# A change to a kernel

A Trainium2 kernel in Tile for eight cores. Each change is traced through the code before it is run; then its result is given, and at the end why.

## The inputs

From the reference program:

~~~python
D_MODEL = 2048
BATCH = 1
SEQ = 256
DEPTH = 2
HEAD_DIM = 128
ATTN_WIDTH = D_MODEL // 2
N_Q_HEADS = ATTN_WIDTH // HEAD_DIM
N_KV_HEADS = max(1, N_Q_HEADS // 4)
GQA_GROUP = N_Q_HEADS // N_KV_HEADS
KV_WIDTH = N_KV_HEADS * HEAD_DIM
WINDOW = 128
BLOCK = 128
GMLP_WIDTH = D_MODEL - ATTN_WIDTH
GMLP_HEAD_DIM = 128
N_GMLP_HEADS = GMLP_WIDTH // GMLP_HEAD_DIM
CHUNK = 128
IN_WIDTH = ATTN_WIDTH + 2 * KV_WIDTH + 2 * GMLP_WIDTH
D_FF = 5632
CONV_WIDTH = 3
ROPE_THETA = 10000.0
EPS = 1e-6
MASK_VALUE = -1e30
kernel_name = "hybrid_window_gqa_sgu_convffn_encoder"
_drawn_inputs = setup_float32
def setup_float32(seed: int = 0) -> dict:
    key = jax.random.key(0)
    ks = jax.random.split(key, 20)
    f32 = jnp.float32
    nrm = lambda k, shape, scale: jax.random.normal(k, shape, f32) * scale
    res_scale = (2.0 * DEPTH) ** -0.5
    return {
        "x": jax.random.normal(ks[0], (BATCH, SEQ, D_MODEL), f32),
        "norm1_g": 1.0 + nrm(ks[1], (DEPTH, D_MODEL), 0.02),
        "w_in": nrm(ks[2], (DEPTH, D_MODEL, IN_WIDTH), D_MODEL ** -0.5),
        "q_norm_g": 1.0 + nrm(ks[3], (DEPTH, HEAD_DIM), 0.02),
        "k_norm_g": 1.0 + nrm(ks[4], (DEPTH, HEAD_DIM), 0.02),
        "sink": nrm(ks[5], (DEPTH, N_Q_HEADS), 0.5),
        "sgu_ln_g": 1.0 + nrm(ks[6], (DEPTH, GMLP_WIDTH), 0.02),
        "sgu_ln_b": nrm(ks[7], (DEPTH, GMLP_WIDTH), 0.02),
        "w_s": nrm(ks[8], (DEPTH, N_GMLP_HEADS, CHUNK, CHUNK), 0.5 * CHUNK ** -0.5),
        "b_s": 1.0 + nrm(ks[9], (DEPTH, N_GMLP_HEADS, CHUNK), 0.02),
        "attn_out_g": 1.0 + nrm(ks[10], (DEPTH, ATTN_WIDTH), 0.02),
        "sgu_out_g": 1.0 + nrm(ks[11], (DEPTH, GMLP_WIDTH), 0.02),
        "w_o": nrm(ks[12], (DEPTH, D_MODEL, D_MODEL), D_MODEL ** -0.5 * res_scale),
        "norm2_g": 1.0 + nrm(ks[13], (DEPTH, D_MODEL), 0.02),
        "w_up": nrm(ks[14], (DEPTH, D_MODEL, 2 * D_FF), D_MODEL ** -0.5),
        "conv_w": nrm(ks[15], (DEPTH, CONV_WIDTH, 2 * D_FF), CONV_WIDTH ** -0.5),
        "conv_b": nrm(ks[16], (DEPTH, 2 * D_FF), 0.01),
        "w_down": nrm(ks[17], (DEPTH, D_FF, D_MODEL), D_FF ** -0.5 * res_scale),
    }
def setup_float32(seed=0):
    import zlib
    import numpy as np
    out = dict(_drawn_inputs(seed))
    spreads = {}
    factors = {'norm1_g': 3.239,
     'q_norm_g': 8.0,
     'k_norm_g': 8.0,
     'sink': 8.0,
     'sgu_ln_g': 8.0,
     'sgu_ln_b': 8.0,
     'b_s': 7.399,
     'attn_out_g': 6.052,
     'sgu_out_g': 6.297,
     'norm2_g': 5.563,
     'conv_b': 8.0}
    for name, (base, spread) in spreads.items():
        noise = np.random.default_rng([zlib.crc32(name.encode()), seed]).standard_normal(out[name].shape)
        drawn = base * np.exp(spread * noise) if base else spread * noise
        out[name] = __import__('jax').numpy.asarray(drawn.astype(out[name].dtype))
    for name, factor in factors.items():
        out[name] = (out[name] * factor).astype(out[name].dtype)
    return out
def setup_inputs():
    return {k: jnp.asarray(v).astype(jnp.bfloat16) for k, v in setup_float32(0).items()}
~~~

## The kernel

This version passes the check below. Parts that the changes do not touch are left out, as marked.

~~~python
import contextlib
import numpy as np
import ml_dtypes
import concourse.bass as bass
import concourse.tile as tile
from concourse import mybir
BF = mybir.dt.bfloat16
HF = mybir.dt.float16
F32 = mybir.dt.float32
AF = mybir.ActivationFunctionType
OP = mybir.AluOpType
AX = mybir.AxisListType
GROUPS = [list(range(8))]
EPS = 1e-6
ALL = ("core_a", "core_b", "hbm")
WINDOW = 3
D, S, DEPTH, HD, FF, FSH = 2048, 256, 2, 128, 5632, 704
# ... lines 18 to 30 left out
def _tables():
# ... lines 32 to 35 left out
    ss = np.concatenate([-s, s], 1)
    tab = np.stack([cc, ss], 1).reshape(2, 128, 2, HD).transpose(1, 2, 0, 3)
# ... lines 38 to 44 left out
class _Plan:
# ... lines 46 to 51 left out
    def op(self, eng, dur, fn, r=(), w=(), banks=(), lat=None, at=0, aset=None, dma=0):
        i = len(self.ops)
        deps = {}
        def add(j, strict=True):
            if j is not None and j != i:
                deps[j] = deps.get(j, False) or strict
        for k in r:
            add(self.writer.get(k))
        for k in w:
            add(self.writer.get(k))
            for j in self.readers.get(k, ()):
                add(j)
        for b in banks:
            for j in b["prev"]:
                add(j)
            if eng == "T" and b["pe"] is not None:
                add(b["pe"], False)
            if eng == "T":
                b["pe"] = i
            b["ops"].append(i)
        for k in r:
            self.readers.setdefault(k, []).append(i)
        for k in w:
            self.writer[k] = i
            self.readers[k] = []
        self.ops.append((eng, dur, fn, deps, self.AFTER[eng] if lat is None else lat, at, aset, dma, self.boost))
        return i
    def bank(self, n):
        b = {"prev": list(self.tenant[n]["ops"]) if n in self.tenant else [], "pe": None, "ops": []}
        if n in self.tenant and not b["prev"]:
            b["prev"] = self.tenant[n]["prev"]
        self.tenant[n] = b
        return b
    def emit(self):
# ... lines 86 to 102 left out
        while len(order) < n:
# ... lines 104 to 114 left out
            eng, dur, fn, deps, lat, _, need, dma, _ = self.ops[i]
# ... lines 116 to 133 left out
def kernel(tc, ins, outs):
    E = mybir.EngineType
    with contextlib.ExitStack() as st:
        st.enter_context(tc.manual_schedule(engines={E.PE, E.Pool, E.SP, E.DVE, E.Activation}))
        _Kernel(tc, ins, outs, st).run()
class _Kernel:
    def __init__(self, tc, ins, outs, st):
        self.tc, self.ins, self.outs, self.nc = tc, ins, outs, tc.nc
        nc = tc.nc
        self.V, self.A, self.T, self.G, self.Q = nc.vector, nc.scalar, nc.tensor, nc.gpsimd, nc.sync
        self.pid = nc.partition_id()
        self.cst = st.enter_context(tc.tile_pool(name="cst", bufs=1))
        self.wp = st.enter_context(tc.tile_pool(name="w", bufs=1))
        self.wk = st.enter_context(tc.tile_pool(name="wk", bufs=1))
        self.ps = st.enter_context(tc.tile_pool(name="ps", bufs=1, space=bass.MemoryType.PSUM))
        self.recent = []
        self.P = _Plan()
# ... lines 151 to 158 stand in the diff
        return self.P.op("A", dur, lambda: self.A.activation(*a, **k), r, w, banks, aset=aset)
    def mm(self, dur, r, w, fn, banks, at=0):
        return self.P.op("T", dur, fn, r, w, banks, at=at)
    def tiny(self, name, n=1):
        return self.cst.tile([128, n], F32, name=name, tag=name)
    def load(self, out, in_):
        return self.Q.dma_start(out=out, in_=in_)
    def dep(self, inst, on):
        self.tc.add_manual_dep(inst.ins, on.ins.name,
                               mybir.DependencyInfo(mybir.DependencyClass.Sync, mybir.DependencyReason.DATA),
                               reason="pace the weight stream")
    def weight(self, out, in_, paced=True):
        d = self.load(out, in_)
# ... lines 172 to 175 left out
    def win_pieces(self, l):
        pid = self.pid
        t = self.wp.tile([128, 16, 448], BF, name="win", tag="win")
        src = self.ins["w_in"][l].rearrange("(k p) c -> p k c", p=128)
# ... lines 180 to 185 left out
    def wo_pieces(self, l):
        t = self.wp.tile([128, 16, 256], BF, name="wo", tag="wo")
        src = self.ins["w_o"][l].rearrange("(k p) c -> p k c", p=128)
        return t, [(t[:, k:k + 4, :], src[:, k:k + 4, :]) for k in (8, 12, 0, 4)]
    def wu_pieces(self, l):
        pid = self.pid
        t = self.wp.tile([128, 16, 1408], BF, name="wu", tag="wu", bufs=2)
        src = self.ins["w_up"][l].rearrange("(k p) c -> p k c", p=128)
# ... lines 194 to 202 left out
    def wd_pieces(self, l):
        t = self.wd_tile()
        src = self.ins["w_down"][l]
        return t, [(t[:n, m, :], src[m * 128:m * 128 + n, :]) for m, n in enumerate((128, 128, 128, 128, 128, 64))]
    def start(self):
        nc, cst, V, T, A, G, P = self.nc, self.cst, self.V, self.T, self.A, self.G, self.P
        ins, pid = self.ins, self.pid
        f_np, b_np = _tables()
        f_d, b_d = nc.inline_tensor(f_np, name="tab_f"), nc.inline_tensor(b_np, name="tab_b")
        xin = self.wd_tile()[:, 0:2, :]
        tf = cst.tile([128, 128], F32, name="tf")
        tab = cst.tile([128, 512], F32, name="tab")
        tb = cst.tile([128, 128], BF, name="tb")
        mask = cst.tile([128, 512], BF, name="mask")
        rowa = cst.tile([18, 128], BF, name="rowa")
        self.load(tb[:], b_d[:, 0:128])
        self.load(rowa[0:16, :], ins["norm1_g"][0:1, :].rearrange("l (a c) -> (l a) c", a=16))
        self.load(rowa[16:18, :], ins["norm1_g"][1:2, bass.ds(pid * 256, 256)].rearrange("l (a c) -> (l a) c", a=2))
        for b in range(2):
            self.load(xin[:, b, :], ins["x"][0, b * 128:b * 128 + 128, :])
# ... lines 223 to 241 stand in the diff
        self.load(rows[6:8, :], ins["sgu_out_g"][:, :])
# ... lines 243 to 248 stand in the diff
        for p in pw[10:]:
            self.weight(*p)
        self.idf, self.idb, self.mask = tf[:], tb[:], mask[:]
        self.tab = tab[:].rearrange("p (t b d) -> p t b d", t=2, b=2)
        self.gqk = gqk
        self.nhalf = cst.tile([128, 1], F32, name="nhalf")
        self.onef = cst.tile([128, 128], F32, name="onef")
        self.oneb = cst.tile([128, 1], BF, name="oneb")
        self.idh = cst.tile([128, 128], HF, name="idh")
        P.op("G", 100, lambda: (G.memset(self.nhalf[:], -0.5), G.memset(self.onef[:], 1.0), G.memset(self.oneb[:], 1.0)),
             w=["ones"])
        P.op("G", 230, lambda: G.tensor_copy(self.idh[:], self.idb), w=["idh"], at=3000)
        self.veca = cst.tile([128, 18], F32, name="veca")
        pv, bk = self.bank(7, [128, 18], BF)
        self.mm(100, [], ["pv"], lambda: T.transpose(pv[:], rowa[:], self.idb[0:18, 0:18]), [bk], at=4000)
        self.v(80, ["pv"], ["veca"], "tensor_copy", self.veca[:], pv[:], banks=[bk])
        n1 = {}
        for b in range(2):
# ... lines 267 to 273 stand in the diff
                    for i in range(4):
                        T.transpose(p[:, i, :], xin[:, b, (4 * q + i) * 128:(4 * q + i) * 128 + 128], self.idb)
                self.mm(400, [], [f"xp{b}{q}"], tr, [bk], at=4500 + 1600 * b)
                dst = self.xga[b][:, 2 * q:2 * q + 2, :].rearrange("p r (j t) -> p (r j) t", j=2)
                if (b, q) != (1, 3):
                    self.v(600, [f"xp{b}{q}", "veca"], [f"xga{b}{q}"], "tensor_tensor", out=dst, in0=p[:],
                           in1=self.veca[:, 4 * q:4 * q + 4].unsqueeze(2).to_broadcast([128, 4, 128]), op=OP.mult, banks=[bk])
                else:
                    def ev(dst=dst, p=p, q=q):
                        for i in range(4):
# ... lines 284 to 290 stand in the diff
        self.v(80, ["pv2"], ["vec"], "tensor_copy", self.vec[:], pv2[:], banks=[bk])
        self.wst = cst.tile([128, 2, 128], BF, name="wst")
        pw_, bk = self.bank(6, [128, 2, 128], BF)
        def trw():
            for l in range(DEPTH):
                T.transpose(pw_[:, l, :], wsn[:, l, :], self.idb)
# ... lines 297 to 311 stand in the diff
        rows = cst.tile([80, 128], BF, name="rowc")
        tail = cst.tile([8, 128], BF, name="rowt")
        cw, cb = ins["conv_w"], ins["conv_b"]
        cwh = cw.rearrange("l t (h f) -> h (l t) f", h=2)
        cbh = cb.rearrange("l (h f) -> h l f", h=2)
        for h in range(2):
            self.load(rows[h * 30:h * 30 + 30, :], cwh[h, :, bass.ds(pid * FSH, 640)].rearrange("x (m c) -> x m c", m=5))
            self.load(rows[60 + h * 10:70 + h * 10, :], cbh[h, :, bass.ds(pid * FSH, 640)].rearrange("l (m c) -> l m c", m=5))
            self.load(tail[0:6, h * 64:h * 64 + 64], cwh[h, :, bass.ds(pid * FSH + 640, 64)])
            self.load(tail[6:8, h * 64:h * 64 + 64], cbh[h, :, bass.ds(pid * FSH + 640, 64)])
        self._rowc, self._rowt = rows, tail
    def ffn_params(self):
        self.vecc = self.cst.tile([128, 88], F32, name="vecc")
        pv, bk = self.bank(0, [128, 88], BF)
        def tr():
            self.T.transpose(pv[:, 0:80], self._rowc[:], self.idb[:80, :80])
            self.T.transpose(pv[:, 80:88], self._rowt[:], self.idb[:8, :8])
        self.mm(200, [], ["pvc"], tr, [bk], at=34000)
# ... lines 330 to 335 stand in the diff
            row = []
            for b in range(2):
# ... lines 338 to 346 stand in the diff
        if t < 3:
            i = 80 + 3 * l + t if m == 10 else (m // 5) * 30 + l * 15 + t * 5 + m % 5
        else:
            i = 86 + l if m == 10 else 60 + (m // 5) * 10 + l * 5 + m % 5
        return self.vecc[:, i:i + 1]
    def rsqrt(self, t, key):
        self.P.op("G", 505, lambda: self.G.tensor_tensor(out=t, in0=t, in1=self.nhalf[:], op=OP.pow), ["ones"], [key])
    def rms_from(self, parts, key, width, name):
        ms, r = self.tiny(name + "m"), self.tiny(name)
        if parts.shape[-1] > 1:
            self.v(80, [key], [name + "m"], "tensor_reduce", out=ms[:], in_=parts, axis=AX.X, op=OP.add)
            parts, key = ms[:], name + "m"
        self.v(70, [key], [name + "m"], "tensor_scalar", out=ms[:], in0=parts, scalar1=1.0 / width, scalar2=EPS, op0=OP.mult, op1=OP.add)
        self.P.op("G", 505, lambda: self.G.tensor_tensor(out=r[:], in0=ms[:], in1=self.nhalf[:], op=OP.pow), [name + "m", "ones"], [name])
# ... lines 361 to 370 left out
    def send(self, us, r, pairs, pattern=None):
        n = self.col["sem"]
        self.col["sem"] += 1
        def go():
            cc = self.cc[1]
            how = {"rearrange": pattern} if pattern else {"repeat": "R p f -> S p R f"}
            inc = sum(cc.remote_dma_broadcast_einops(d, s_, remote_sem=cc.sems[n], **how) for d, s_, _ in pairs)
            cc.wait_inc(cc.sems[n], inc, acquire=[d for d, _, _ in pairs])
        self.P.op("G", 60 * len(pairs), go, [*r, "col"], [k for _, _, k in pairs], lat=740 + us, dma=us)
    def send_x(self, b, srcs, gain, gk, xg, xk):
        xs = self.wk.tile([128, 2, 128], HF, name=f"xs{b}", tag=f"xs{b}")
        (a0, k0, b0), (a1, k1, b1) = srcs
        self.act(200, [k0, gk], [f"xs{b}0"], xs[:, 0, :], a0, AF.Copy, scale=gain(0), banks=[b0])
        self.v(200, [k1, gk], [f"xs{b}1"], "tensor_scalar", out=xs[:, 1, :], in0=a1, scalar1=gain(1), scalar2=None, op0=OP.mult, banks=[b1])
        self.send(1456, [f"xs{b}0", f"xs{b}1"], [(xg[b], xs[:].rearrange("p j t -> p (j t)"), xk)])
# ... lines 386 to 392 stand in the diff
        self.xga = [cst.tile([128, 8, 256], HF, name=f"xga{b}") for b in range(2)]
        self.ssa = [cst.tile([128, 8, 1], F32, name=f"ssa{b}") for b in range(2)]
        self.ssb = [cst.tile([128, 8, 1], F32, name=f"ssb{b}") for b in range(2)]
        self.lng = [cst.tile([128, 8, 2], F32, name=f"lng{b}") for b in range(2)]
        self.kvg = [cst.tile([128, 8, 64], HF, name=f"kvg{b}") for b in range(2)]
        self.mss = [[cst.tile([128, 8, 1], F32, name=f"mss{i}{b}") for b in range(2)] for i in range(2)]
        ds = [cst.tile([128, 2048], BF, name=f"dsend{b}") for b in range(2)]
        self.dsend = [d[:].rearrange("p (j s c) -> p j s c", j=2, s=8) for d in ds]
        self.xgb = [d[:].bitcast(HF).rearrange("p (r c) -> p r c", r=8) for d in ds]
        dr = [[cst.tile([128, 8, 128], BF, name=f"drecv{b}{j}") for j in range(2)] for b in range(2)]
        self.drecv = dr
        self.mg = [[dr[i][b][:].bitcast(HF) for b in range(2)] for i in range(2)]
        self.xres = [cst.tile([128, 256], F32, name=f"xres{b}") for b in range(2)]
        ap = lambda ts: [t[:] for t in ts]
        kv_outs = ap(self.kvg) + ap(self.lng)
# ... lines 408 to 414 left out
        win, n1 = self.start()
# ... lines 416 to 437 left out
    def seg(self, l, win, b, pt, bk, name, c0, c1, parts, at=0, step=0):
        per = 16 // parts
        for i in range(parts):
            def go(ks=range(i * per, i * per + per)):
                for k in ks:
                    self.T.matmul(pt[:, c0:c1], self.xga[b][:, k // 2, (k % 2) * 128:(k % 2) * 128 + 128], win[:, k, c0:c1],
                                  start=(k == 0), stop=(k == 15))
            qs = sorted({k // 4 for k in range(i * per, i * per + per)})
            self.mm(per * max(40, (c1 - c0) * 0.52), [f"xga{b}{q}" for q in qs], [f"{name}"], go, [bk], at=(at + step * i) if at else 0)
    def mixer_in(self, l, win, n1):
        P, wk = self.P, self.wk
        first = l == 0
        self.kh = wk.tile([128, 256], HF, name="kh", tag="kh")
# ... lines 451 to 457 stand in the diff
                    self.seg(l, win, b, *pts[b], f"pt{b}{n}", c0, c1, parts, at[n], 1500)
        else:
            for b in range(2):
                self.seg(l, win, b, *pts[b], f"pt{b}kv", 0, 64, 1)
                self.seg(l, win, b, *pts[b], f"pt{b}g", 64, 320, 4)
                self.seg(l, win, b, *pts[b], f"pt{b}q", 320, 448, 2)
        self.g, self.qt, self.rq, self.nrq, self.vt = {}, {}, {}, {}, {}
        for b in range(2):
            pt, bk = pts[b]
            r1, r1k = n1[b][1], f"n1{b}"
            gvk, guk = (f"pt{b}gv", f"pt{b}gu") if first else (f"pt{b}g", f"pt{b}g")
            kvs = wk.tile([128, 64], HF, name=f"kvs{b}", tag=f"kvs{b}")
            self.v(135, [f"pt{b}kv", r1k], [f"kvs{b}"], "tensor_scalar", out=kvs[:], in0=pt[:, 0:64], scalar1=r1[:], scalar2=None,
                   op0=OP.mult, banks=[bk])
            self.send(364, [f"kvs{b}"], [(self.kvg[b][:], kvs[:], f"kvg{b}")])
# ... lines 473 to 483 stand in the diff
            t = wk.tile([128, 258], F32, name=f"k{b}", tag=f"hb1{b}")
# ... lines 485 to 505 stand in the diff
            qk = [f"pt{b}q"]
# ... lines 507 to 519 stand in the diff
            self.v(70, [f"rq{b}"], [f"nrq{b}"], "tensor_scalar", out=nrq[:], in0=rq[:], scalar1=-1.0, scalar2=None, op0=OP.mult)
            self.rq[b], self.nrq[b] = rq, nrq
    def split_t(self, n, src, key, hi, lo, hk, lk):
        p, bk = self.bank(n, [128, 128])
        self.mm(230, [key], [hk + "p"], lambda: self.T.transpose(p[:], src, self.idf), [bk])
        self.act(160, [hk + "p"], [hk], hi, p[:], AF.Copy, banks=[bk])
        self.v(200, [hk + "p", hk], [lk], "tensor_tensor", out=lo, in0=p[:], in1=hi, op=OP.subtract, banks=[bk])
    def mixer_out(self, l, wo):
# ... lines 528 to 533 stand in the diff
            def score(b=b, sc=sc, qh=qh, ql=ql):
                T.matmul(sc[:], self.idb, self.mask[:, b * 256:b * 256 + 256], start=True, stop=False)
                T.matmul(sc[:], qh[:], kh[:], start=False, stop=False)
                T.matmul(sc[:], qh[:], kl[:], start=False, stop=False)
                T.matmul(sc[:], ql[:], kh[:], start=False, stop=True)
            self.mm(560, ["kh0", "kh1", "kl0", "kl1", f"qh{b}", f"ql{b}"], [f"sc{b}"], score, [bk])
            mx, nm, es, den = sm(f"mx{b}"), sm(f"nm{b}"), sm(f"es{b}"), sm(f"den{b}")
            self.v(330, [f"sc{b}"], [f"mx{b}"], "tensor_reduce", out=mx[:], in_=sc[:], axis=AX.X, op=OP.max, banks=[bk])
            self.v(70, [f"mx{b}", f"nrq{b}", "nsk"], [f"nm{b}"], "tensor_scalar", out=nm[:], in0=mx[:], scalar1=self.nrq[b][:],
                   scalar2=self.nsk[:, l:l + 1], op0=OP.mult, op1=OP.min)
            pb = wk.tile([128, 256], HF, name=f"pb{b}", tag=f"pb{b}")
            self.act(190, [f"nm{b}", "sk", "gu0", "gu1"], [f"es{b}"], es[:], nm[:], AF.Exp, bias=self.sk[:, l:l + 1], aset="exp")
# ... lines 546 to 550 left out
            self.v(163, [f"den{b}", "idh"], [f"dd{b}"], "tensor_scalar", out=dd[:], in0=self.idh[:], scalar1=den[:], scalar2=None, op0=OP.mult)
# ... lines 552 to 555 left out
            self.mm(200, [f"pb{b}", f"dd{b}"], [f"pp{b}"], tr, [bk])
            pts = [wk.tile([128, 128], HF, name=f"pts{b}{kb}", tag=f"pts{b}{kb}") for kb in range(2)]
            self.v(200, [f"pp{b}"], [f"pts{b}0"], "tensor_copy", pts[0][:], pp[:, 0, :], banks=[bk])
            self.act(160, [f"pp{b}"], [f"pts{b}1"], pts[1][:], pp[:, 1, :], AF.Copy, banks=[bk])
            at, bk = self.bank(6 + b, [128, 128])
            def pv(at=at, pts=pts):
                for kb in range(2):
                    T.matmul(at[:], vt[kb][:], pts[kb][:], start=(kb == 0), stop=(kb == 1))
            self.mm(200, [f"pts{b}0", f"pts{b}1", "vt0", "vt1"], [f"at{b}"], pv, [bk])
            sq = wk.tile([128, 128], BF, name=f"sq{b}", tag=f"sq{b}")
            self.act(160, [f"at{b}"], [f"sq{b}"], sq[:], at[:], AF.Square, banks=[bk])
            ma = wk.tile([128, 128], HF, name=f"ma{b}", tag=f"ma{b}")
# ... lines 568 to 610 stand in the diff
                        T.matmul(po[:, i, :], self.mg[i][b][:, r, :], wo[:, i * 8 + r, :], start=(r == 0), stop=(r == 7))
                self.mm(1200, [f"dr{i}{b}"], [f"po{b}{i}"], half, [bk])
# ... lines 613 to 622 stand in the diff
            self.send_x(b, [(p[:, j, :], f"xt{b}{j}", bk) for j in range(2)], gain, "vec", self.xgb, f"ds{b}")
            self.send_ss(b, self.ssb, f"ssb{b}")
            r2[b] = self.rms_from(self.ssb[b][:].rearrange("p r o -> p (r o)"), f"ssb{b}", D, f"n2{b}")[1]
        return r2
    def up(self, l, wu, r2):
        T, wk = self.T, self.wk
        hs = self.hs = wk.tile([128, 6, 256], BF, name="hs", tag="hs")
        self.order = ORDER = (0, 1, 2, 3, 5, 4)
        def cols(m, h):
            if m == 5:
                return 896
            return (h * 256 + m * 128) if m < 2 else (512 + h * 512 + (m - 2) * 128)
# ... lines 635 to 641 stand in the diff
        self.act(270, ["rbp"], ["rb"], rb[:], pb[:], AF.Copy, banks=[bk])
        for n, m in enumerate(ORDER):
            nt = 2 if m < 5 else 1
            pu, bk = self.bank((4, 5, 6, 7, 2, 3)[n], [128, 2, 256])
            for b in range(2):
                for h in range(nt):
                    for part in range(2):
                        def go(pu=pu, b=b, h=h, m=m, part=part):
                            for k in range(part * 8, part * 8 + 8):
                                T.matmul(pu[:, h, b * 128:b * 128 + 128], wu[:, k, cols(m, h):cols(m, h) + 128],
                                         self.xgb[b][:, k // 2, (k % 2) * 128:(k % 2) * 128 + 128], start=(k == 0), stop=(k == 15))
                        self.mm(530, [f"ds{b}"], [f"pu{m}{h}"], go, [bk])
# ... lines 654 to 669 left out
            sk = f"sl{n % 2}"
# ... lines 671 to 679 left out
    def down_half(self, wd, b, j, n):
        T = self.T
        ms, hs = list(self.order), self.hs
        wj = wd[:].rearrange("p m (s j c) -> p m j s c", s=8, j=2)
        keys = []
        tiles = [self.bank(n + c, [128, 512]) for c in range(2)]
        for group in (ms[:4], ms[4:5], ms[5:]):
            for c in range(2):
                pd, bk = tiles[c]
                def go(group=group, c=c, pd=pd):
# ... lines 690 to 694 left out
        for c in range(2):
            pd, bk = tiles[c]
            dst = self.dsend[b][:, j, 4 * c:4 * c + 4, :].rearrange("p s f -> p (s f)")
            k = f"dsx{b}{j}{c}"
            keys.append(k)
            if c:
                self.act(480, [f"pd{b}{j}{c}"], [k, f"ds{b}"], dst, pd[:], AF.Copy, banks=[bk])
            else:
                self.v(600, [f"pd{b}{j}{c}"], [k, f"ds{b}"], "tensor_copy", dst, pd[:], banks=[bk])
        self.send(728, keys + [f"ds{b}"], [(self.drecv[b][j][:], self.dsend[b][:, j], f"dr{b}{j}")], "R P S F -> S P R F")
    def fold(self, b, j, n, out, key):
        p, bk = self.bank(n, [128, 128])
        def go():
# ... lines 708 to 714 stand in the diff
        gain = lambda j: self.veca[:, 16 + j:17 + j]
        for i, (b, j, n) in enumerate(((0, 0, 4), (0, 1, 6), (1, 0, 2), (1, 1, 4))):
            self.down_half(wd, b, j, n)
        n1 = {}
        for b in range(2):
            srcs = []
            for j in range(2):
                p, bk = self.bank(j, [128, 128])
                def go(p=p, b=b, j=j):
# ... lines 724 to 730 stand in the diff
            self.act(200, [k0, "veca"], [f"xs{b}0"], xs[:, 0, :], a0, AF.Copy, scale=gain(0), banks=[b0])
            self.v(200, [k1, "veca"], [f"xs{b}1"], "tensor_scalar", out=xs[:, 1, :], in0=a1, scalar1=gain(1), scalar2=None, op0=OP.mult,
                   banks=[b1])
# ... lines 734 to 740 stand in the diff
    def send_multi(self, us, r, dst, src, keys):
        self.send(us, r, [(dst, src, keys[0])])
        i = len(self.P.ops) - 1
        deps = self.P.ops[i][3]
        for k in keys[1:]:
            for j in [self.P.writer.get(k), *self.P.readers.get(k, ())]:
                if j is not None and j != i:
                    deps[j] = True
            self.P.writer[k] = i
            self.P.readers[k] = []
    def down_last(self, l, wd):
        og = [t[:].bitcast(BF) for t in self.xga]
# ... lines 753 to 762 left out
~~~

## The check

Each version is built for the chip and then run in the instruction-level simulator with its race detector on. The run must end, and the outputs must be finite and agree with the reference within bounds. A version can fail by a data race, a semaphore race, a deadlock, NaN or inf, wrong values, a read of memory that it has not written, or a refusal by the build. The simulator fills memory that was never written with NaN and refuses most reads of bytes that still belong to an earlier tile. Tile gives a tile its slot at its first write; tiles of one tag take their slots in the order in which the code first writes them, while other ready work may be reordered; a deadlock over slots is found when the kernel is built. The race detector takes semaphore waits and drains, with what follows from them, as order. Queue order serves between TensorE's matmuls and transposes, except in the row-tile case below; on another engine it does not order a compute instruction's write after an earlier compute instruction's read, whatever the distance. It also counts as data races, when nothing orders them, two engines on one PSUM bank and 32-partition quadrant, reads included; two matmuls from different row tiles of one tiling mode into one bank and quadrant; and two Pool instructions in which different Q7 cores both read or both write the same 16 partitions, the cores being counted from each operand's start partition. A wait on an engine's compute instruction covers its earlier compute instructions. Most reads of SBUF or PSUM bytes last written under another tensor's name are refused, padding included.

## Change 1, to the kernel above

~~~diff
--- before.py
+++ after.py
@@ -151,8 +151,8 @@
         self.cc = None
     def bank(self, n, shape, dt=F32):
         return self.ps.tile(shape, dt, name=f"bank{n}", tag=f"bank{n}"), self.P.bank(n)
-    def v(self, dur, r, w, name, *a, banks=(), **k):
-        return self.P.op("V", dur, lambda: getattr(self.V, name)(*a, **k), r, w, banks)
+    def v(self, dur, r, w, name, *a, banks=(), at=0, **k):
+        return self.P.op("V", dur, lambda: getattr(self.V, name)(*a, **k), r, w, banks, at=at)
     def act(self, dur, r, w, *a, banks=(), aset=None, **k):
         if k.get("accum_out") is not None:
             dur += 93
@@ -223,19 +223,15 @@
         win, pw = self.win_pieces(0)
         for p in pw[0:2]:
             self.weight(*p, paced=False)
+        self.load(tab[:], f_d[:, 128:640])
+        gqk = cst.tile([128, 2, 2, 128], BF, name="gqk")
+        for i, n in enumerate(("k_norm_g", "q_norm_g")):
+            self.load(gqk[:, 1 - i], ins[n][:, :].unsqueeze(0).to_broadcast([128, 2, 128]))
+        self.load(tf[:], f_d[:, 0:128])
         for p in pw[2:6]:
             self.weight(*p)
-        gqk = cst.tile([128, 2, 2, 128], BF, name="gqk")
-        for i, n in enumerate(("q_norm_g", "k_norm_g")):
-            self.load(gqk[:, i], ins[n][:, :].unsqueeze(0).to_broadcast([128, 2, 128]))
-        self.load(tab[:], f_d[:, 128:640])
-        self.load(tf[:], f_d[:, 0:128])
         wsn = cst.tile([128, 2, 128], BF, name="wsn")
         self.load(wsn[:], ins["w_s"][:, 0].rearrange("l p q -> p l q"))
-        self.lgb = cst.tile([128, 2, 128], BF, name="lgb")
-        self.load(self.lgb[:], ins["sgu_ln_g"][:, :].unsqueeze(0).to_broadcast([128, 2, 128]))
-        lbb = cst.tile([128, 2, 128], BF, name="lbb")
-        self.load(lbb[:], ins["sgu_ln_b"][:, :].unsqueeze(0).to_broadcast([128, 2, 128]))
         rows = cst.tile([10, 128], BF, name="rows")
         self.load(rows[0:4, :], ins["norm2_g"][:, :].rearrange("l (a c) -> (l a) c", a=2))
         self.load(rows[4:6, :], ins["attn_out_g"][:, :])
@@ -243,6 +239,10 @@
         self.load(rows[8:10, :], ins["b_s"][:, 0, :])
         for p in pw[6:10]:
             self.weight(*p)
+        self.lgb = cst.tile([128, 2, 128], BF, name="lgb")
+        self.load(self.lgb[:], ins["sgu_ln_g"][:, :].unsqueeze(0).to_broadcast([128, 2, 128]))
+        lbb = cst.tile([128, 2, 128], BF, name="lbb")
+        self.load(lbb[:], ins["sgu_ln_b"][:, :].unsqueeze(0).to_broadcast([128, 2, 128]))
         skb = cst.tile([128, 2], BF, name="skb")
         self.load(skb[:], ins["sink"][:, :].rearrange("l o -> o l").to_broadcast([128, 2]))
         self.load(mask[:], b_d[:, 128:640])
@@ -267,7 +267,7 @@
             ss = self.tiny(f"ss0{b}")
             junk = self.wk.tile([128, 2048], BF, name="junk0", tag="hs")
             P.op("A", 1900, lambda b=b, ss=ss, junk=junk: A.activation(junk[:], xin[:, b, :], AF.Square, accum_out=ss[:]),
-                 w=["junk0", f"ss0{b}"], at=5000 + 1600 * b)
+                 w=[f"ss0{b}"], at=5000 + 1600 * b)
             for q in range(4):
                 p, bk = self.bank((b * 4 + q) % 7, [128, 4, 128], BF)
                 def tr(p=p, b=b, q=q):
@@ -284,7 +284,7 @@
                             A.activation(dst[:, i, :], p[:, i, :], AF.Copy, scale=self.veca[:, 4 * q + i:4 * q + i + 1])
                     P.op("A", 1000, ev, [f"xp{b}{q}", "veca"], [f"xga{b}{q}"], [bk])
             n1[b] = self.rms_from(ss[:], f"ss0{b}", D, f"n1{b}")
-            P.op("G", 340, lambda b=b: G.tensor_copy(self.xres[b][:], xin[:, b, bass.ds(pid * 256, 256)]), w=[f"xres{b}"], at=9000)
+            P.op("G", 340, lambda b=b: G.tensor_copy(self.xres[b][:], xin[:, b, bass.ds(pid * 256, 256)]), w=[f"xres{b}0", f"xres{b}128"], at=9000)
         self.vec = cst.tile([128, 10], F32, name="vec")
         pv2, bk = self.bank(7, [128, 10], BF)
         self.mm(100, [], ["pv2"], lambda: T.transpose(pv2[:], rows[:], self.idb[:10, :10]), [bk], at=17500)
@@ -297,15 +297,15 @@
         self.mm(200, [], ["pw"], trw, [bk], at=17500)
         self.v(200, ["pw"], ["wst"], "tensor_copy", self.wst[:], pw_[:], banks=[bk])
         rs = self.tiny("rs", 2)
-        self.v(335, [], ["rs"], "tensor_reduce", out=rs[:], in_=wsn[:], axis=AX.X, op=OP.add)
+        self.v(335, [], ["rs"], "tensor_reduce", out=rs[:], in_=wsn[:], axis=AX.X, op=OP.add, at=17500)
         self.cct = cst.tile([128, 2, 128], F32, name="cct")
         for l in range(DEPTH):
-            self.v(260, ["rs", "vec"], ["cct"], "tensor_scalar", out=self.cct[:, l, :], in0=lbb[:, l, :], scalar1=rs[:, l:l + 1],
-                   scalar2=self.vec[:, 8 + l:9 + l], op0=OP.mult, op1=OP.add)
+            self.v(260, ["rs", "vec"], [f"cct{l}"], "tensor_scalar", out=self.cct[:, l, :], in0=lbb[:, l, :], scalar1=rs[:, l:l + 1],
+                   scalar2=self.vec[:, 8 + l:9 + l], op0=OP.mult, op1=OP.add, at=20000)
         self.sk = self.tiny("sk", 2)
         self.nsk = self.tiny("nsk", 2)
-        self.v(70, [], ["sk"], "tensor_copy", self.sk[:], skb[:])
-        self.v(70, [], ["nsk"], "tensor_scalar", out=self.nsk[:], in0=skb[:], scalar1=-1.0, scalar2=None, op0=OP.mult)
+        self.v(70, [], ["sk"], "tensor_copy", self.sk[:], skb[:], at=20000)
+        self.v(70, [], ["nsk"], "tensor_scalar", out=self.nsk[:], in0=skb[:], scalar1=-1.0, scalar2=None, op0=OP.mult, at=20000)
         return win, n1
     def load_ffn_params(self):
         cst, ins, pid = self.cst, self.ins, self.pid
@@ -330,6 +330,7 @@
         self.v(120, ["pvc"], ["vecc"], "tensor_copy", self.vecc[:], pv[:], banks=[bk])
     def rope_tables(self, l):
         tab = self.tab
+        at = 11500 if l == 0 else 0
         self.tabs = []
         for i in (1, 0):
             g = self.gqk[:, i, l, :]
@@ -338,9 +339,9 @@
                 k = f"rope{i}{b}"
                 tcs = self.cst.tile([128, 128], F32, name=f"tc{i}{b}", tag=f"tc{i}{b}")
                 tsn = self.cst.tile([128, 128], F32, name=f"ts{i}{b}", tag=f"ts{i}{b}")
-                self.v(200, [], [k + "c"], "tensor_tensor", out=tcs[:], in0=tab[:, 0, b, :], in1=g, op=OP.mult)
-                self.v(135, [], [k + "s"], "tensor_tensor", out=tsn[:, 0:64], in0=tab[:, 1, b, 0:64], in1=g[:, 64:128], op=OP.mult)
-                self.v(135, [], [k + "s"], "tensor_tensor", out=tsn[:, 64:128], in0=tab[:, 1, b, 64:128], in1=g[:, 0:64], op=OP.mult)
+                self.v(200, [], [k + "c"], "tensor_tensor", out=tcs[:], in0=tab[:, 0, b, :], in1=g, op=OP.mult, at=at)
+                self.v(135, [], [k + "s0"], "tensor_tensor", out=tsn[:, 0:64], in0=tab[:, 1, b, 0:64], in1=g[:, 64:128], op=OP.mult, at=at)
+                self.v(135, [], [k + "s1"], "tensor_tensor", out=tsn[:, 64:128], in0=tab[:, 1, b, 64:128], in1=g[:, 0:64], op=OP.mult, at=at)
                 row.append((tcs, tsn))
             self.tabs.insert(0, row)
     def cw(self, l, t, m):
@@ -386,7 +387,7 @@
     def send_ss(self, b, dst, key):
         junk = self.wk.tile([128, 256], BF, name="junk", tag="junk")
         ss = self.tiny(f"ss{b}")
-        self.act(310, [f"xres{b}"], [f"ss{b}", "junk"], junk[:], self.xres[b][:], AF.Square, accum_out=ss[:])
+        self.act(310, [f"xres{b}0", f"xres{b}128"], [f"ss{b}"], junk[:], self.xres[b][:], AF.Square, accum_out=ss[:])
         self.send(20, [f"ss{b}"], [(dst[b][:], ss[:], key)])
     def run(self):
         nc, tc, cst, P = self.nc, self.tc, self.cst, self.P
@@ -451,7 +452,7 @@
         self.kl = wk.tile([128, 256], HF, name="kl", tag="kl")
         pts = [self.bank(4 + b, [128, 448]) for b in range(2)]
         segs = (("kv", 0, 64, 1), ("gv", 64, 192, 2), ("gu", 192, 320, 2), ("q", 320, 448, 2))
-        at = {"kv": 9500, "gv": 11500, "gu": 14500, "q": 18000}
+        at = {"kv": 9000, "gv": 12500, "gu": 16500, "q": 20000}
         if first:
             for n, c0, c1, parts in segs:
                 for b in range(2):
@@ -473,11 +474,11 @@
             g = wk.tile([128, 258], F32, name=f"gate{b}", tag=f"ac0{b}")
             self.g[b] = g
             lns = self.tiny(f"lns{b}", 2)
-            self.act(200, [gvk, r1k], [f"gv{b}", f"lns{b}"], g[:, 0:128], pt[:, 64:192], AF.Gelu_apprx_tanh, scale=r1[:],
+            self.act(200, [gvk, r1k], [f"gv{b}", f"lns{b}a"], g[:, 0:128], pt[:, 64:192], AF.Gelu_apprx_tanh, scale=r1[:],
                      accum_out=lns[:, 0:1], banks=[bk], aset="gelu")
             junk = wk.tile([128, 128], BF, name="junk2", tag="junk2")
-            self.act(200, [f"gv{b}"], [f"lns{b}", "junk2"], junk[:], g[:, 0:128], AF.Square, accum_out=lns[:, 1:2])
-            self.send(23, [f"lns{b}"], [(self.lng[b][:], lns[:], f"lng{b}")])
+            self.act(200, [f"gv{b}"], [f"lns{b}"], junk[:], g[:, 0:128], AF.Square, accum_out=lns[:, 1:2])
+            self.send(23, [f"lns{b}a", f"lns{b}"], [(self.lng[b][:], lns[:], f"lng{b}")])
             self.act(250, [guk, r1k], [f"gu{b}"], g[:, 128:256], pt[:, 192:320], AF.Gelu_apprx_tanh, scale=r1[:], banks=[bk], aset="gelu")
             kvh = (self.pid // 4) * 2
             half = lambda i, n=1, b=b, kvh=kvh: self.kvg[b][:, bass.ds(kvh + i, n), :].rearrange("p h c -> p (h c)")
@@ -485,21 +486,21 @@
             dst, tmp = t[:, 0:128], t[:, 128:256]
             ssk, rk = self.tiny(f"ssk{b}"), self.tiny(f"rk{b}")
             kk = [f"kvg{b}"]
-            self.act(200, kk, [f"ssk{b}", "junk2"], junk[:], half(0, 2), AF.Square, accum_out=ssk[:])
+            self.act(200, kk, [f"ssk{b}"], junk[:], half(0, 2), AF.Square, accum_out=ssk[:])
             tcs, tsn = self.tabs[1][b]
             self.v(200, kk + [f"rope1{b}c"], [f"k{b}d"], "tensor_tensor", out=dst, in0=half(0, 2), in1=tcs[:], op=OP.mult)
             for h in range(2):
                 s = slice(h * 64, h * 64 + 64)
-                self.v(135, kk + [f"rope1{b}s"], [f"k{b}t"], "tensor_tensor", out=tmp[:, s], in0=half(1 - h), in1=tsn[:, s], op=OP.mult)
+                self.v(135, kk + [f"rope1{b}s{h}"], [f"k{b}t{h}"], "tensor_tensor", out=tmp[:, s], in0=half(1 - h), in1=tsn[:, s], op=OP.mult)
             self.v(70, [f"ssk{b}"], [f"rk{b}"], "tensor_scalar", out=rk[:], in0=ssk[:], scalar1=EPS * HD, scalar2=None, op0=OP.add)
             self.rsqrt(rk[:], f"rk{b}")
-            self.v(200, [f"k{b}t"], [f"k{b}d"], "tensor_tensor", out=dst, in0=dst, in1=tmp, op=OP.add)
+            self.v(200, [f"k{b}t0", f"k{b}t1"], [f"k{b}d"], "tensor_tensor", out=dst, in0=dst, in1=tmp, op=OP.add)
             self.vt[b] = wk.tile([128, 128], HF, name=f"vt{b}", tag=f"vt{b}")
             self.act(160, kk, [f"vt{b}"], self.vt[b][:], half(4, 2), AF.Copy)
-            self.v(195, [f"k{b}d", f"rk{b}"], [f"k{b}t"], "tensor_scalar", out=tmp, in0=dst, scalar1=rk[:], scalar2=float(HD) ** 0.5,
+            self.v(195, [f"k{b}d", f"rk{b}"], [f"k{b}t0", f"k{b}t1"], "tensor_scalar", out=tmp, in0=dst, scalar1=rk[:], scalar2=float(HD) ** 0.5,
                    op0=OP.mult, op1=OP.mult)
             s = slice(b * 128, b * 128 + 128)
-            self.split_t(b, tmp, f"k{b}t", self.kh[:, s], self.kl[:, s], f"kh{b}", f"kl{b}")
+            self.split_t(b, tmp, f"k{b}t0", self.kh[:, s], self.kl[:, s], f"kh{b}", f"kl{b}")
             t = wk.tile([128, 258], F32, name=f"q{b}", tag=f"hb0{b}")
             src, dst, tmp = pt[:, 320:448], t[:, 0:128], t[:, 128:256]
             tcs, tsn = self.tabs[0][b]
@@ -507,13 +508,13 @@
             self.v(200, qk + [f"rope0{b}c"], [f"q{b}d"], "tensor_tensor", out=dst, in0=src, in1=tcs[:], op=OP.mult, banks=[bk])
             for h in range(2):
                 s = slice(h * 64, h * 64 + 64)
-                self.v(135, qk + [f"rope0{b}s"], [f"q{b}t"], "tensor_tensor", out=tmp[:, s], in0=src[:, 64 - h * 64:128 - h * 64],
+                self.v(135, qk + [f"rope0{b}s{h}"], [f"q{b}t{h}"], "tensor_tensor", out=tmp[:, s], in0=src[:, 64 - h * 64:128 - h * 64],
                        in1=tsn[:, s], op=OP.mult, banks=[bk])
-            self.v(200, [f"q{b}t"], [f"q{b}d"], "tensor_tensor", out=dst, in0=dst, in1=tmp, op=OP.add)
+            self.v(200, [f"q{b}t0", f"q{b}t1"], [f"q{b}d"], "tensor_tensor", out=dst, in0=dst, in1=tmp, op=OP.add)
             self.qt[b] = [wk.tile([128, 128], HF, name=f"q{n}{b}", tag=f"q{n}{b}") for n in "hl"]
             self.split_t(2 + b, dst, f"q{b}d", self.qt[b][0][:], self.qt[b][1][:], f"qh{b}", f"ql{b}")
             ssq, rq, nrq = self.tiny(f"ssq{b}"), self.tiny(f"rq{b}"), self.tiny(f"nrq{b}")
-            self.act(200, qk, [f"ssq{b}", "junk2"], junk[:], src, AF.Square, accum_out=ssq[:], banks=[bk])
+            self.act(200, qk, [f"ssq{b}"], junk[:], src, AF.Square, accum_out=ssq[:], banks=[bk])
             self.v(70, [f"ssq{b}", f"n1{b}m"], [f"rq{b}"], "scalar_tensor_tensor", out=rq[:], in0=n1[b][0][:], scalar=EPS * HD, in1=ssq[:],
                    op0=OP.mult, op1=OP.add)
             self.rsqrt(rq[:], f"rq{b}")
@@ -528,6 +529,34 @@
         T, wk, P = self.T, self.wk, self.P
         sm = self.tiny
         kh, kl, vt, g = self.kh, self.kl, self.vt, self.g
+        for b in range(2):
+            mv, mu2 = sm(f"mv{b}", 2), sm(f"mu{b}")
+            k = f"mu{b}"
+            self.v(85, [f"lng{b}"], [f"mv{b}"], "tensor_reduce", out=mv[:], in_=self.lng[b][:].rearrange("p r j -> p j r"), axis=AX.X, op=OP.add)
+            self.v(70, [], [f"mv{b}"], "tensor_scalar", out=mv[:], in0=mv[:], scalar1=1.0 / 1024, scalar2=None, op0=OP.mult)
+            self.v(70, [f"mv{b}"], [k], "scalar_tensor_tensor", out=mu2[:], in0=mv[:, 0:1], scalar=mv[:, 0:1], in1=mv[:, 1:2],
+                   op0=OP.mult, op1=OP.subtract)
+            self.v(70, [], [k], "tensor_scalar", out=mu2[:], in0=mu2[:], scalar1=-1.0, scalar2=0.0, op0=OP.mult, op1=OP.max)
+            self.v(70, [], [k], "tensor_scalar", out=mu2[:], in0=mu2[:], scalar1=EPS, scalar2=None, op0=OP.add)
+            self.rsqrt(mu2[:], k)
+            z = wk.tile([128, 128], HF, name=f"zn{b}", tag=f"zn{b}")
+            self.v(130, [f"gv{b}", f"mv{b}", k], [f"z{b}"], "tensor_scalar", out=z[:], in0=self.g[b][:, 0:128], scalar1=mv[:, 0:1],
+                   scalar2=mu2[:], op0=OP.subtract, op1=OP.mult)
+            f, bk = self.bank(b, [128, 128])
+            self.mm(80, [f"z{b}", "wst"], [f"f{b}"], lambda f=f, z=z: T.matmul(f[:], self.wst[:, l, :], z[:], start=True, stop=True), [bk])
+            t = wk.tile([128, 258], F32, name=f"sg{b}", tag=f"ac1{b}")
+            self.v(200, [f"f{b}"], [f"sg{b}"], "tensor_tensor", out=t[:, 0:128], in0=f[:], in1=self.lgb[:, l, :], op=OP.mult, banks=[bk])
+            self.v(200, [f"cct{l}"], [f"sg{b}"], "tensor_tensor", out=t[:, 128:256], in0=t[:, 0:128], in1=self.cct[:, l, :], op=OP.add)
+            sg = wk.tile([128, 128], HF, name=f"sgh{b}", tag=f"sgh{b}")
+            self.v(200, [f"sg{b}", f"gu{b}"], [f"sgh{b}"], "tensor_tensor", out=sg[:], in0=t[:, 128:256], in1=self.g[b][:, 128:256], op=OP.mult)
+            sss = sm(f"sss{b}")
+            p, bk = self.bank(b, [128, 128], HF)
+            self.mm(80, [f"sgh{b}", "idh"], [f"sgt{b}"], lambda p=p, sg=sg: T.transpose(p[:], sg[:], self.idh[:]), [bk])
+            ms = wk.tile([128, 128], HF, name=f"ms{b}", tag=f"ms{b}")
+            self.act(250, [f"sgt{b}", "vec"], [f"ms{b}"], ms[:], p[:], AF.Copy, scale=self.vec[:, 6 + l:7 + l], banks=[bk])
+            junk = wk.tile([128, 128], BF, name="junk2", tag="junk2")
+            self.act(200, [f"sgh{b}"], [f"sss{b}"], junk[:], sg[:], AF.Square, accum_out=sss[:])
+            self.send(740, [f"ms{b}", f"sss{b}"], [(self.mg[1][b], ms[:], f"dr1{b}"), (self.mss[1][b][:], sss[:], f"mss1{b}")])
         for b in range(2):
             sc, bk = self.bank(6 + b, [128, 256])
             qh, ql = self.qt[b]
@@ -568,43 +597,15 @@
             self.v(200, [f"at{b}", "vec"], [f"ma{b}"], "tensor_scalar", out=ma[:], in0=at[:], scalar1=self.vec[:, 4 + l:5 + l], scalar2=None,
                    op0=OP.mult, banks=[bk])
             self.send(728, [f"ma{b}"], [(self.mg[0][b], ma[:], f"dr0{b}")])
-            ps, bk = self.bank(b, [128, 1])
+            ps, bk = self.bank(2 + b, [128, 1])
             self.mm(60, [f"sq{b}", "ones"], [f"ps{b}"], lambda ps=ps, sq=sq: T.matmul(ps[:], sq[:], self.oneb[:], start=True, stop=True), [bk])
             sa = sm(f"sa{b}")
             self.v(65, [f"ps{b}"], [f"sa{b}"], "tensor_copy", sa[:], ps[:], banks=[bk])
             self.send(12, [f"sa{b}"], [(self.mss[0][b][:], sa[:], f"mss0{b}")])
-        for b in range(2):
-            mv, mu2 = sm(f"mv{b}", 2), sm(f"mu{b}")
-            k = f"mu{b}"
-            self.v(85, [f"lng{b}"], [f"mv{b}"], "tensor_reduce", out=mv[:], in_=self.lng[b][:].rearrange("p r j -> p j r"), axis=AX.X, op=OP.add)
-            self.v(70, [], [f"mv{b}"], "tensor_scalar", out=mv[:], in0=mv[:], scalar1=1.0 / 1024, scalar2=None, op0=OP.mult)
-            self.v(70, [f"mv{b}"], [k], "scalar_tensor_tensor", out=mu2[:], in0=mv[:, 0:1], scalar=mv[:, 0:1], in1=mv[:, 1:2],
-                   op0=OP.mult, op1=OP.subtract)
-            self.v(70, [], [k], "tensor_scalar", out=mu2[:], in0=mu2[:], scalar1=-1.0, scalar2=0.0, op0=OP.mult, op1=OP.max)
-            self.v(70, [], [k], "tensor_scalar", out=mu2[:], in0=mu2[:], scalar1=EPS, scalar2=None, op0=OP.add)
-            self.rsqrt(mu2[:], k)
-            z = wk.tile([128, 128], HF, name=f"zn{b}", tag=f"zn{b}")
-            self.v(130, [f"gv{b}", f"mv{b}", k], [f"z{b}"], "tensor_scalar", out=z[:], in0=self.g[b][:, 0:128], scalar1=mv[:, 0:1],
-                   scalar2=mu2[:], op0=OP.subtract, op1=OP.mult)
-            f, bk = self.bank(2 * b, [128, 128])
-            self.mm(80, [f"z{b}", "wst"], [f"f{b}"], lambda f=f, z=z: T.matmul(f[:], self.wst[:, l, :], z[:], start=True, stop=True), [bk])
-            t = wk.tile([128, 258], F32, name=f"sg{b}", tag=f"ac1{b}")
-            self.v(200, [f"f{b}"], [f"sg{b}"], "tensor_tensor", out=t[:, 0:128], in0=f[:], in1=self.lgb[:, l, :], op=OP.mult, banks=[bk])
-            self.v(200, ["cct"], [f"sg{b}"], "tensor_tensor", out=t[:, 128:256], in0=t[:, 0:128], in1=self.cct[:, l, :], op=OP.add)
-            sg = wk.tile([128, 128], HF, name=f"sgh{b}", tag=f"sgh{b}")
-            self.v(200, [f"sg{b}", f"gu{b}"], [f"sgh{b}"], "tensor_tensor", out=sg[:], in0=t[:, 128:256], in1=self.g[b][:, 128:256], op=OP.mult)
-            sss = sm(f"sss{b}")
-            p, bk = self.bank(1 + 2 * b, [128, 128], HF)
-            self.mm(80, [f"sgh{b}", "idh"], [f"sgt{b}"], lambda p=p, sg=sg: T.transpose(p[:], sg[:], self.idh[:]), [bk])
-            ms = wk.tile([128, 128], HF, name=f"ms{b}", tag=f"ms{b}")
-            self.act(250, [f"sgt{b}", "vec"], [f"ms{b}"], ms[:], p[:], AF.Copy, scale=self.vec[:, 6 + l:7 + l], banks=[bk])
-            junk = wk.tile([128, 128], BF, name="junk2", tag="junk2")
-            self.act(200, [f"sgh{b}"], [f"sss{b}", "junk2"], junk[:], sg[:], AF.Square, accum_out=sss[:])
-            self.send(740, [f"ms{b}", f"sss{b}"], [(self.mg[1][b], ms[:], f"dr1{b}"), (self.mss[1][b][:], sss[:], f"mss1{b}")])
         r2 = {}
         gain = lambda j: self.vec[:, 2 * l + j:2 * l + j + 1]
         for b in range(2):
-            po, bk = self.bank(2 + b, [128, 2, 256])
+            po, bk = self.bank(b, [128, 2, 256])
             for i in (1, 0):
                 def half(i=i, b=b, po=po):
                     for r in range(8):
@@ -613,10 +614,10 @@
                 _, rr = self.rms_from(self.mss[i][b][:].rearrange("p r o -> p (r o)"), f"mss{i}{b}", 1024, f"rr{i}{b}")
                 for c in ((0, 256),) if i else ((0, 128), (128, 256)):
                     s = slice(*c)
-                    self.v(395 if i else 263, [f"po{b}{i}", f"rr{i}{b}"], [f"xres{b}"] if i else [f"xres{b}", f"xres{b}{c[0]}"],
+                    self.v(395 if i else 263, [f"po{b}{i}", f"rr{i}{b}"], [f"xres{b}0", f"xres{b}128"] if i else [f"xres{b}{c[0]}"],
                            "scalar_tensor_tensor", out=self.xres[b][:, s], in0=po[:, i, s], scalar=rr[:], in1=self.xres[b][:, s],
                            op0=OP.mult, op1=OP.add, banks=[bk])
-            p, bk = self.bank(b, [128, 2, 128])
+            p, bk = self.bank(2 + b, [128, 2, 128])
             for j in range(2):
                 self.mm(230, [f"xres{b}{j * 128}"], [f"xt{b}{j}"], lambda p=p, j=j, b=b: T.transpose(
                     p[:, j, :], self.xres[b][:, j * 128:j * 128 + 128], self.idf), [bk])
@@ -635,7 +636,7 @@
         dg = wk.tile([128, 2, 128], F32, name="dg", tag="dg")
         for b in range(2):
             self.v(195, [f"n2{b}"], [f"dg{b}"], "tensor_scalar", out=dg[:, b, :], in0=self.idf, scalar1=r2[b][:], scalar2=None, op0=OP.mult)
-        pb, bk = self.bank(1, [128, 256])
+        pb, bk = self.bank(0, [128, 256])
         self.mm(560, ["dg0", "dg1", "ones"], ["rbp"], lambda: T.matmul(pb[:], self.onef[:], dg[:].rearrange("p b t -> p (b t)"),
                                                                      start=True, stop=True), [bk])
         rb = wk.tile([128, 256], F32, name="rbc", tag="rbc")
@@ -708,7 +709,7 @@
             for r in range(8):
                 self.T.matmul(p[:], self.idb, self.drecv[b][j][:, r, :], start=(r == 0), stop=(r == 7))
         self.mm(540, [f"dr{b}{j}"], [f"fo{b}{j}"], go, [bk])
-        self.v(200, [f"fo{b}{j}", f"xres{b}"], key, "tensor_tensor", out=out, in0=p[:], in1=self.xres[b][:, j * 128:j * 128 + 128],
+        self.v(200, [f"fo{b}{j}", f"xres{b}{j * 128}"], key, "tensor_tensor", out=out, in0=p[:], in1=self.xres[b][:, j * 128:j * 128 + 128],
                op=OP.add, banks=[bk])
     def down(self, l, wd):
         T = self.T
@@ -724,7 +725,7 @@
                     T.matmul(p[:], self.xres[b][:, j * 128:j * 128 + 128], self.idf, start=True, stop=False)
                     for r in range(8):
                         T.matmul(p[:], self.drecv[b][j][:, r, :], self.idb, start=False, stop=(r == 7))
-                self.mm(800, [f"dr{b}{j}", f"xres{b}"], [f"ft{b}{j}"], go, [bk])
+                self.mm(800, [f"dr{b}{j}", f"xres{b}{j * 128}"], [f"ft{b}{j}"], go, [bk])
                 srcs.append((p[:], f"ft{b}{j}", bk))
             xs = self.wk.tile([128, 2, 128], HF, name=f"xs{b}", tag=f"xs{b}")
             (a0, k0, b0), (a1, k1, b1) = srcs
@@ -734,7 +735,7 @@
             self.send_multi(1456, [f"xs{b}0", f"xs{b}1"], self.xga[b][:], xs[:].rearrange("p j t -> p (j t)"),
                             [f"xga{b}{q}" for q in range(4)])
             for j in range(2):
-                self.fold(b, j, 6 + b, self.xres[b][:, j * 128:j * 128 + 128], [f"xres{b}"])
+                self.fold(b, j, 6 + b, self.xres[b][:, j * 128:j * 128 + 128], [f"xres{b}{j * 128}"])
             self.send_ss(b, self.ssa, f"ssa{b}")
             n1[b] = self.rms_from(self.ssa[b][:].rearrange("p r o -> p (r o)"), f"ssa{b}", D, f"n1{b}")
         return n1
~~~

### Trace

1. The diff, in order.
   - `v` gains `at`, passed to `P.op`.
   - `start`: loads of `tab`, `gqk`, `tf` move ahead of `pw[2:6]`; the `gqk` loop is reversed; `lgb`, `lbb` load later.
   - `junk0` (tag `hs`) loses its plan key; `xres` keys become `xres{b}0` and `xres{b}128`.
   - `rs`, `cct`, `sk`, `nsk` gain start times; `cct` becomes `cct0`, `cct1`.
   - `rope_tables` gains a start time, and the sine key splits into `s0`, `s1`.
   - `send_ss` drops key `junk` (tag `junk`).
   - `mixer_in`: new `at` times; the `lns` key gains an `a` half; key `junk2` leaves three ACT squares; rope temporaries split by half.
   - `mixer_out`: the gating block moves ahead of attention. Its banks become `b`, `ps` and the xres transposes use `2 + b`, `po` uses `b`. Key `junk2` leaves its square.
   - `up`: `pb` moves from bank 1 to bank 0. `fold` and `down` use per-half `xres` keys.

2. `gqk`. With i=0, n is `k_norm_g` and the index is `1 - i` = 1; with i=1, n is `q_norm_g` and the index is 0. Before, q went to 0 and k to 1. The contents are equal. `tab`, `tf` and `gqk` are whole tiles loaded once, and the move changes only SP issue order.

3. `lgb` and `lbb` are now loaded after `pw[6:10]`. Could `cct` read `lbb` first? The `cct` lambda is traced at emit, after every load call in `start`, so Tile records a read after the DMA write. `cct{l}` is read in the gating block under the same l, and both layers' keys are written. This closes.

4. `xres` keys. The copy in `start` writes both. In `po`, i=1 writes both; i=0 writes `xres{b}0` for columns 0:128 and `xres{b}128` for 128:256. The transposes read `xres{b}{j * 128}`, so j=1 reads `xres{b}128`. `fold` reads and writes the same half, and `send_ss` reads both. Every consumer names the half whose columns it touches.

5. `lns`. The Gelu writes column 0 under `lns{b}a`, the Square writes column 1 under `lns{b}`, and the send reads both. A layer-1 writer of either key waits in the plan for the layer-0 send. This closes.

6. PSUM banks. Does any moved use lose its predecessor? `bank(n)` copies the previous tenant's ops into `prev`, and each op with that bank depends on all of them. Bank 0 in `mixer_out`: the k split, then `f0`, `sgt0`, `po0`, then in layer 0 the transposes of `ffn_params`, then `pb` in `up`. Bank 2: the q split, any unprinted tenant, `ps0`, the xres transpose. `f` is evacuated by a VectorE read before `sgt` can use the bank, because that read is in `b["ops"]`. Two engines in one bank stay ordered. `po` is [128, 2, 256] fp32 = 2048 bytes, one full bank; its two halves run with i=1 first, each started with `start=(r == 0)`. Clearing the written bits for the second half leaves the finished first half's data in place, as the Trainium skill's PSUM page says bits and not data are cleared.

7. Halved rope keys. `k{b}t0` and `k{b}t1` are both read by the add and both written by the scaling. `split_t` reads under `k{b}t0`, whose last writer is that scaling. The halves of `tsn` are written and read by VectorE under `s0` and `s1`, matched by `h`. `h` = 0 writes `tmp[:, 0:64]` from `tsn[:, 0:64]`, key `s0`. These agree.

8. One-use scratch. `junk0` is a new tile per b, each with one access, as is `junk` in `send_ss`. Whichever is written first, its last access is that same write, so the next tile of the tag can follow. Removing those keys strands no slot.

9. `junk2`. `junk = wk.tile([128, 128], BF, name="junk2", tag="junk2")` runs once per b in `mixer_in`, in a pool with `bufs=1`, so tile J0 (b=0) and tile J1 (b=1) share one slot. Each has three writers on ACT: the gate square after `gv{b}`, the square giving `ssk{b}`, and the square giving `ssq{b}`. Before, all wrote key `junk2`, so the plan chained J0's three ahead of J1's first. Now nothing in the plan does.

10. Can J1's first write be emitted before J0's last? For layer 0, the gate matmuls of both b have `at` 12500, in two parts 1500 apart, so near 14000 `pt0gv` and `pt1gv` are both complete. The Gelus at 200 each and the gate squares follow near 14500. `ssq0` needs `pt0q`, whose parts start at 20000 and 21500. So the J1 gate square is ready several thousand units before J0's `ssq` square. `ssk0` also waits on the `kvg0` exchange. The body of `emit` is left out; its ops carry start times, durations and engines, and the added V `at` values of 17500 and 20000, on ops placed before `mixer_in`, make sense only if later-listed ready work overtakes.

11. Does that order matter to Tile? A slot is given at first write, and J1 needs J0's release, which depends on all of J0's accessors, `ssq0` among them. ACT order would be: gate square J0, gate square J1, ..., `ssq0` square J0. The second waits on the fourth, and `manual_schedule` lists Activation, so ACT keeps the order in which the squares are emitted. `ssq0` cannot start before the J1 square, which waits for it. This is a cycle, found at build.

12. Does another line force the order? The J1 gate square's keys are read `gv1` and write `lns1`. `gv1` depends on `pt1gv` and `n11`. `ssq0` reads `pt0q` and bank 4; the J1 square names no bank. No printed edge joins them. The `mixer_out` square uses one more tile of tag `junk2`, released only after J1's own `ssq1`; its input comes after the LayerNorm exchange, so it may also come early.

13. Weighing. Loads, keys, banks and `lns` close. The removed `junk2` key leaves two three-use tiles in a single slot with interleaved writers, and by the printed start times the interleaving is to be expected. The forecast is a slot deadlock at build. The remaining doubt is the unprinted `emit`, which could keep program order on ACT.

Verdict before the run: it deadlocks (chance of passing: 24 in 100).

### Result

The version deadlocked.

~~~text
concourse.bass_interp.DeadlockException: Deadlock detected!
Tile junk2_334 (needed by I-761, InstActivation from kernel.py::159) is waiting for a slot of tag 'junk2' (without tag= or offset=, a tile's tag is its name) of pool 'wk' (bufs=1); all of that tag's slots are held by junk2_318.
Tile win_255 (needed by I-256, InstDMACopy from kernel.py::165) is waiting for a slot of tag 'win' (without tag= or offset=, a tile's tag is its name) of pool 'w' (bufs=1); all of that tag's slots are held by win_148.
If the tiles on a line above must be live at the same time, raise bufs= for their tag or give some of them another tag.
Core 0, ins I-257, InstDMACopy from kernel.py::165 deadlocked waiting for instruction I-256, InstDMACopy from kernel.py::165 to start in instruction I-257
Core 0, ins I-258, InstDMACopy from kernel.py::165 deadlocked waiting for instruction I-257, InstDMACopy from kernel.py::165 to start in instruction I-258
Core 0, ins I-262, InstDMACopy from kernel.py::165 deadlocked waiting for instruction I-261, InstDMACopy from concourse/kernel
~~~

## Trying a fix

Steps 9 to 11 found it: junk2_334 is J1, whose gate square I-761 needs the slot that junk2_318, J0, holds until its later squares. The win_255 line is likely a consequence, and the last line is cut. One tile per square, written once, cures it. The split sine keys leave a similar opening in `tsn`.

~~~diff
--- before.py
+++ after.py
@@ -341,5 +341,5 @@
                 tsn = self.cst.tile([128, 128], F32, name=f"ts{i}{b}", tag=f"ts{i}{b}")
                 self.v(200, [], [k + "c"], "tensor_tensor", out=tcs[:], in0=tab[:, 0, b, :], in1=g, op=OP.mult, at=at)
-                self.v(135, [], [k + "s0"], "tensor_tensor", out=tsn[:, 0:64], in0=tab[:, 1, b, 0:64], in1=g[:, 64:128], op=OP.mult, at=at)
+                self.v(135, [], [k + "s0", k + "s1"], "tensor_tensor", out=tsn[:, 0:64], in0=tab[:, 1, b, 0:64], in1=g[:, 64:128], op=OP.mult, at=at)
                 self.v(135, [], [k + "s1"], "tensor_tensor", out=tsn[:, 64:128], in0=tab[:, 1, b, 64:128], in1=g[:, 0:64], op=OP.mult, at=at)
                 row.append((tcs, tsn))
@@ -487,4 +487,5 @@
             ssk, rk = self.tiny(f"ssk{b}"), self.tiny(f"rk{b}")
             kk = [f"kvg{b}"]
+            junk = wk.tile([128, 128], BF, name="junk2", tag="junk2")
             self.act(200, kk, [f"ssk{b}"], junk[:], half(0, 2), AF.Square, accum_out=ssk[:])
             tcs, tsn = self.tabs[1][b]
@@ -515,4 +516,5 @@
             self.split_t(2 + b, dst, f"q{b}d", self.qt[b][0][:], self.qt[b][1][:], f"qh{b}", f"ql{b}")
             ssq, rq, nrq = self.tiny(f"ssq{b}"), self.tiny(f"rq{b}"), self.tiny(f"nrq{b}")
+            junk = wk.tile([128, 128], BF, name="junk2", tag="junk2")
             self.act(200, qk, [f"ssq{b}"], junk[:], src, AF.Square, accum_out=ssq[:], banks=[bk])
             self.v(70, [f"ssq{b}", f"n1{b}m"], [f"rq{b}"], "scalar_tensor_tensor", out=rq[:], in0=n1[b][0][:], scalar=EPS * HD, in1=ssq[:],
~~~

Every `junk2` tile now has one access, on ACT, so in any order the next write waits only for an earlier ACT instruction; no space is added. The first sine write of layer 1 now follows both readers of the old `tsn`. What remains is what the deadlock may have hidden: the gating block sends `dr1{b}` without waiting for attention, so a peer's last fold read might be unordered, and left-out code may still use an old `xres` key. Passing is likelier than not. Chance of passing: 77 in 100.

The patched version passed the check.

The run confirms the `junk2` repair; the patched version was not run on a chip. It cures the fault: the start times that plan the gate squares ahead of the `ssq` squares are kept. That I-761 is J1's gate square was not shown: the message names only an activation traced at `kernel.py::159`, the line in `act` that all the squares share, so it may as well be the square that gives `ssk1`. The `tsn` opening exists in the plan, but whether it could be taken rests on the left-out `emit` and calls of `rope_tables`. Its need is unproven; it gives up the independence of the two sine writes.

## Why change 1 failed

With `bufs=1` the slot passes to the next tile of its tag only after the last access of the tile that holds it, so on one engine whose order `manual_schedule` fixes, those accesses must all come before the next tile's first write. In the passing kernel the shared plan key `"junk2"` gave that order by making each square depend on the one before it. With one access per tile, no key is needed.

On a chip. The build stops while the instructions are being ordered, so no program exists and nothing reaches a chip.

The trace in hindsight. The forecast was right. Step 9 found the lost key and step 11 the cycle. Step 10 rested on the left-out body of `emit` and inferred reordering from the start times; the result settles that a later `junk2` tile was reached while an earlier one held the slot. The ACT order in step 11 is likewise inferred: the `ssk` squares wait for `kvg{b}` and not for the gate matmuls, so either may come first, and the cycle is the same. Step 10 is false in "near 14000 `pt0gv` and `pt1gv` are both complete": the second parts have a start time of 14000 and are planned at 8 × 66.56, about 532 each on one engine, so the first of the two ends no earlier than about 14530 and the second about 530 later. Its "Gelus at 200 each" is false too, since `act` adds 93 for `accum_out`, and so the gate squares come later than "near 14500". The conclusion stands, because the q parts start at 20000 and 21500. Step 12 is false in "one more tile of tag `junk2`, released only after J1's own `ssq1`": `mixer_out` makes two such tiles, one per `b`, and it is J1's slot that is released after `ssq1`. Step 8's tiles have one access each, and the message names neither tag.

To carry over. When a change drops a scratch buffer's key from a hand-made ordering plan, count the accesses of each tile of that tag: with one slot and several accesses per tile, check that something else keeps one tile's last access before the next tile's first.
